# A change to a kernel

A Trainium2 kernel in Tile. Each change is traced through the code before it is run; then its result is given, and at the end why.

## The inputs

From the reference program:

~~~python
D_MODEL = 1024
BATCH = 1
SEQ = 2048
DEPTH = 1
CHUNK = 64
LRU_WIDTH = 512
LRU_HEADS = 8
LRU_HEAD_DIM = LRU_WIDTH // LRU_HEADS
LRU_CONV_WIDTH = 4
LRU_C = 8.0
GMLP_WIDTH = 512
GMLP_GROUPS = 4
GMLP_GROUP_DIM = GMLP_WIDTH // GMLP_GROUPS
GMLP_BLOCK = 128
MIX_WIDTH = LRU_WIDTH + GMLP_WIDTH
IN_COLS = 2 * LRU_WIDTH + 2 * GMLP_WIDTH
D_FF = 3 * D_MODEL
FFN_CONV_WIDTH = 3
N_MOD = 6
EPS = 1e-6
kernel_name = "hybrid_rglru_gmlp_convffn_block"
_first_inputs = setup_inputs
_narrow_inputs = setup_inputs
~~~

The reference program's inputs, by name, type and shape:

~~~text
x: float32 [1, 2048, 1024]
c: float32 [1, 1024]
w_ada: float32 [1, 1024, 6144]
b_ada: float32 [1, 6144]
g_mix_pre: float32 [1, 1024]
g_mix_post: float32 [1, 1024]
w_in: float32 [1, 1024, 2048]
conv_w: float32 [1, 4, 512]
conv_b: float32 [1, 512]
w_rgate: float32 [1, 8, 64, 64]
b_rgate: float32 [1, 8, 64]
w_igate: float32 [1, 8, 64, 64]
b_igate: float32 [1, 8, 64]
lru_a: float32 [1, 512]
v_norm_g: float32 [1, 512]
v_norm_b: float32 [1, 512]
w_spatial: float32 [1, 4, 128, 128]
b_spatial: float32 [1, 4, 128]
g_lru_out: float32 [1, 512]
g_gmlp_out: float32 [1, 512]
w_out: float32 [1, 1024, 1024]
g_ffn_pre: float32 [1, 1024]
g_ffn_post: float32 [1, 1024]
w_up: float32 [1, 1024, 6144]
ffn_conv_w: float32 [1, 3, 6144]
ffn_conv_b: float32 [1, 6144]
w_down: float32 [1, 3072, 1024]
~~~

## The kernel

This version passes the check below. Parts that the changes do not touch are left out, as marked.

~~~python
from contextlib import ExitStack
import numpy as np
import concourse.bass as bass
import concourse.tile as tile
from concourse import mybir
from concourse._compat import with_exitstack
from concourse.masks import make_identity
F32 = mybir.dt.float32
F32R = mybir.dt.float32r
AF = mybir.ActivationFunctionType
ALU = mybir.AluOpType
P = 128
D = 1024
SEQ = 2048
ND = D // P
TC = 512
NC = SEQ // TC
FT = 1024
NFC = SEQ // FT
NF = 24
GROUPS = [(0, 1), (1, 1), (2, 2), (4, 2), (6, 1), (7, 1)]
EPS = 1e-6
_COLS = [("c", 8), ("b_ada", 48), ("g_mix_pre", 8), ("g_mix_post", 8), ("conv_w", 16), ("conv_b", 4),
         ("b_rgate", 4), ("b_igate", 4), ("lru_a", 4), ("g_lru_out", 4), ("g_gmlp_out", 4),
         ("g_ffn_pre", 8), ("g_ffn_post", 8), ("ffn_conv_w", 144), ("ffn_conv_b", 48), ("v_norm_g", 4)]
_OFF = {}
# ... lines 27 to 30 left out
NCOL = _n
@with_exitstack
def block_kernel(ctx: ExitStack, tc: tile.TileContext, xt, cols, rows, wada, wada_r, win_k, win_s, win_v, wgate, wsp, wout, wup, wdown, out):
    nc = tc.nc
    const = ctx.enter_context(tc.tile_pool(name="const", bufs=1))
    tp = hp = ctx.enter_context(tc.tile_pool(name="tp", bufs=36))
    wp = ctx.enter_context(tc.tile_pool(name="wp", bufs=8))
    rw = ctx.enter_context(tc.tile_pool(name="rw", bufs=4))
    lp = ctx.enter_context(tc.tile_pool(name="lp", bufs=3))
    rp = ctx.enter_context(tc.tile_pool(name="rp", bufs=6))
    sp = ctx.enter_context(tc.tile_pool(name="sp", bufs=1))
    mixer_ps = ExitStack()
    ps = mixer_ps.enter_context(tc.tile_pool(name="ps", bufs=4, space=bass.MemoryType.PSUM))
    dram = ctx.enter_context(tc.tile_pool(name="dram", bufs=1, space=bass.MemoryType.DRAM))
    vec, act, pool, pe, sync = nc.vector, nc.scalar, nc.gpsimd, nc.tensor, nc.sync
    def t4(name):
        return tp.tile([P, 2, 512], F32, tag="t4", name=name)
    def y4(name):
        return tp.tile([P, 2, 512], F32R, tag="t4", name=name)
    def h4(name):
        return hp.tile([P, 2, 512], F32R, tag="t4", name=name)
    def psum(name):
        return ps.tile([P, 2, 512], F32, tag="ps", name=name)
    banks = []
    def bank(name):
        return banks[0].tile([P, 512], F32, tag="pf", name=name) if banks else psum(name)[:, 0]
    def bc2(ap):
        return ap.unsqueeze(1).broadcast_to([P, 2, 512])
    def ks(ts, k):
        return ts[k // 2][:, k % 2]
    bg = []
    def tick():
        for g in list(bg):
            try:
                next(g)
            except StopIteration:
                bg.remove(g)
    def drain(*gens):
        for g in gens or list(bg):
            for _ in g:
                pass
            if g in bg:
                bg.remove(g)
    def start(*gens):
        bg.extend(gens)
        return gens
    def wait(n):
        for _ in range(n):
            yield
    prm = const.tile([P, NCOL], F32, name="prm")
    sync.dma_start(out=prm, in_=cols)
    def col(name, j=0):
        o = _OFF[name] + j
        return prm[:, o:o + 1]
    def colr(name, j, n):
        o = _OFF[name] + j
        return prm[:, o:o + n]
    onesf = tp.tile([P, P], F32, tag="t4", name="onesf")
    vec.memset(onesf, 1.0 / D)
    onesD = const.tile([P, P], F32R, name="onesD")
    vec.tensor_copy(out=onesD, in_=onesf)
    ident = const.tile([P, P], F32, name="ident")
    make_identity(nc, ident)
    one = const.tile([P, 1], F32, name="one")
    vec.memset(one, 1.0)
    epst = const.tile([P, 1], F32, name="epst")
    vec.memset(epst, EPS)
    mhalf = const.tile([P, 4], F32, name="mhalf")
    pool.memset(mhalf, -0.5)
    x2d = dram.tile([NFC, P, ND, FT], F32, name="x2d")
    gd = dram.tile([NFC, P, NF, FT], F32, name="gd")
    o2d = dram.tile([2, P, 4, 2, 512], F32, name="o2d")
    def split(hi, lo, src, eng, leng=None):
        if eng == "act":
            act.copy(out=hi, in_=src)
        elif eng == "pool":
            pool.tensor_scalar(out=hi, in0=src, scalar1=1.0, scalar2=0.0, op0=ALU.mult, op1=ALU.add)
        else:
            vec.tensor_copy(out=hi, in_=src)
        (leng or vec).tensor_tensor(out=lo, in0=src, in1=hi.bitcast(F32), op=ALU.subtract)
    def weight(src, shape, name, eng="act", leng=None, mk=None, ahead=200, mkraw=None):
        with tc.high_priority(offset=ahead):
            raw = mkraw(f"{name}_r") if mkraw else rw.tile(shape, F32, tag="wraw", name=f"{name}_r")
            sync.dma_start(out=raw, in_=src)
            if mk is None:
                hi = wp.tile(shape, F32R, tag="w", name=f"{name}_h")
                lo = wp.tile(shape, F32R, tag="w", name=f"{name}_l")
            else:
                hi, lo = mk(shape, f"{name}_h"), mk(shape, f"{name}_l")
            split(hi, lo, raw, eng, leng)
        return hi, lo
    kept = {}
    def weight_once(key, src, shape, name, leng):
        if key in kept:
            with tc.high_priority(offset=200):
                hi = wp.tile(shape, F32R, tag="w", name=f"{name}_h")
                lo = wp.tile(shape, F32R, tag="w", name=f"{name}_l")
# ... lines 128 to 131 left out
        kept[key] = [dram.tile(shape, F32, name=f"kept_{key[0]}{key[1]}_{q}") for q in range(2)]
# ... lines 133 to 135 left out
    def h_like(shape, name):
        return hp.tile(shape, F32R, tag="t4", name=name)
    def mm3(out, w, m, first, last):
        (wh, wl), (mh, ml) = w, m
        pe.matmul(out=out, lhsT=wh, rhs=mh, start=first, stop=False)
        pe.matmul(out=out, lhsT=wh, rhs=ml, start=False, stop=False)
        pe.matmul(out=out, lhsT=wl, rhs=mh, start=False, stop=last)
    def mm3x2(outs, w, ms, first, last):
        (wh, wl) = w
        for o, (mh, ml) in zip(outs, ms):
            pe.matmul(out=o, lhsT=wh, rhs=mh, start=first, stop=False)
            pe.matmul(out=o, lhsT=wh, rhs=ml, start=False, stop=False)
        for o, (mh, ml) in zip(outs, ms):
            pe.matmul(out=o, lhsT=wl, rhs=mh, start=False, stop=last)
    def rms_split(ssum, name, n=512):
        with tc.high_priority(offset=100):
            shl = y4(f"{name}_hl")
            split(shl[:, 0, :n], shl[:, 1, :n], ssum, "dve")
        return shl
    def rms_bcast(shl, scale, name, tag="r2", bufs=2, n=512):
        pt = bank(f"{name}_m")
        for q in range(2):
            pe.matmul(out=pt[:, :n], lhsT=onesD, rhs=shl[:, q, :n], start=(q == 0), stop=(q == 1))
        r = rp.tile([P, 512], F32, tag="r", name=f"{name}_r")
        with tc.high_priority(offset=100):
            act.activation(out=r[:, :n], in_=pt[:, :n], func=AF.Sqrt, scale=scale, bias=epst)
            vec.reciprocal(out=r[:, :n], in_=r[:, :n])
        return r
    class SumSq:
        def __init__(self, name, eng=None):
            self.acc, self.name, self.n, self.eng = None, name, 0, eng or pool
        def add(self, t):
            s = t4(f"{self.name}_s{self.n}")
            self.n += 1
            act.activation(out=s, in_=t, func=AF.Square)
            if self.acc is None:
                self.acc = s
            else:
                self.eng.tensor_tensor(out=self.acc, in0=self.acc, in1=s, op=ALU.add)
        def done(self):
            a = self.acc
            vec.tensor_tensor(out=a[:, 0], in0=a[:, 0], in1=a[:, 1], op=ALU.add)
            return rms_split(a[:, 0], self.name)
    def load_x(src, c, j, name, mk=None):
        x = mk(f"{name}_{j}") if mk else lp.tile([P, 2, 512], F32, tag="ld", name=f"{name}_{j}")
        sync.dma_start(out=x, in_=src[c // 2, :, 2 * j:2 * j + 2, (c % 2) * 512:(c % 2) * 512 + 512])
        return x
    rx = {}
    h = {}
    def x_rms(c, late=2):
        q = SumSq(f"n{c}")
        for j in range(4):
            q.add(load_x(xt, c, j, f"xq{c}"))
            yield
        yield
        hl = q.done()
        yield from wait(late)
        rx[c] = rms_bcast(hl, 1.0, f"n{c}", "rr", 4)
    def build_h(src, c, hl, s, sh, name):
        hi, lo = hl
        r = rx[c]
        for j in range(4):
            x = load_x(src, c, j, name)
            hi.append(h4(f"{name}hi{j}"))
            lo.append(h4(f"{name}lo{j}"))
            for b in range(2):
                d = 2 * j + b
                vec.scalar_tensor_tensor(out=x[:, b], in0=x[:, b], scalar=s[:, d:d + 1], in1=r, op0=ALU.mult, op1=ALU.mult)
                act.activation(out=hi[j][:, b], in_=x[:, b], func=AF.Identity, bias=sh[:, d:d + 1])
            for b in range(2):
                d = 2 * j + b
                vec.scalar_tensor_tensor(out=lo[j][:, b], in0=x[:, b], scalar=sh[:, d:d + 1], in1=hi[j][:, b].bitcast(F32), op0=ALU.add, op1=ALU.subtract)
            yield
    cact = const.tile([P, 8], F32, name="cact")
    act.activation(out=cact, in_=colr("c", 0, 8), func=AF.Silu)
    modc = const.tile([P, 48], F32, name="modc")
    modv = modc.rearrange("p (m k) -> p m k", k=8)
    bav = colr("b_ada", 0, 48).rearrange("p (m k) -> p m k", k=8)
    def ada_task(m, pause=0):
        acc = tp.tile([P, 8, P], F32, tag="t4", name=f"ada_m{m}")
        flat = acc.rearrange("p k c -> p (k c)")
        for kt in range(8):
            w = lp.tile([P, 8 * P], F32, tag="ld", name=f"wada_{m}_{kt}")
            sync.dma_start(out=w, in_=wada_r[m - 2, kt])
            if kt == 0:
                vec.tensor_scalar(out=flat, in0=w, scalar1=cact[:, 0:1], scalar2=None, op0=ALU.mult)
            else:
                vec.scalar_tensor_tensor(out=flat, in0=w, scalar=cact[:, kt:kt + 1], in1=flat, op0=ALU.mult, op1=ALU.add)
            yield from wait(1 + pause)
        yield from wait(5)
        o = modv[:, m]
        for q in range(2):
            pt = bank(f"adaps_m{m}_{q}").rearrange("p (b c) -> p b c", c=P)
            for kb in range(4):
                pe.transpose(out=pt[:, kb], in_=acc[:, 4 * q + kb], identity=ident)
            vec.tensor_reduce(out=o[:, 4 * q:4 * q + 4], in_=pt, axis=mybir.AxisListType.X, op=ALU.add)
        vec.tensor_tensor(out=o, in0=o, in1=bav[:, m], op=ALU.add)
    sm = const.tile([P, 8], F32, name="sm")
    shm = modc[:, 0:8]
    gm = const.tile([P, 8], F32, name="gm")
    sf = const.tile([P, 8], F32, name="sf")
    shf = modc[:, 24:32]
    gf = const.tile([P, 8], F32, name="gf")
    tails = const.tile([P, NC, 4, 3], F32, name="tails")
    hlast = const.tile([P, NC, 4], F32, name="hlast")
    m8sp = const.tile([P, 4], F32, name="m8sp")
    p4sp = const.tile([P, 4], F32, name="p4sp")
    def softplus():
        la = colr("lru_a", 0, 4)
        e1, e2, e3, e4, spl = [const.tile([P, 4], F32, name=f"spt{i}") for i in range(5)]
        vec.scalar_tensor_tensor(out=e1, in0=la, scalar=-1.0, in1=la, op0=ALU.mult, op1=ALU.max)
        act.activation(out=e2, in_=e1, func=AF.Exp, scale=-1.0)
        vec.tensor_scalar(out=e3, in0=e2, scalar1=2.0, scalar2=None, op0=ALU.add)
        vec.reciprocal(out=e3, in_=e3)
        vec.tensor_tensor(out=e2, in0=e2, in1=e3, op=ALU.mult)
        vec.tensor_tensor(out=e3, in0=e2, in1=e2, op=ALU.mult)
        nt = 9
        vec.tensor_scalar(out=e4, in0=e3, scalar1=1.0 / (2 * nt + 1), scalar2=1.0 / (2 * nt - 1), op0=ALU.mult, op1=ALU.add)
        for n in range(nt - 2, -1, -1):
            vec.tensor_tensor(out=e4, in0=e4, in1=e3, op=ALU.mult)
            vec.tensor_scalar(out=e4, in0=e4, scalar1=1.0 / (2 * n + 1), scalar2=None, op0=ALU.add)
        vec.tensor_tensor(out=e4, in0=e4, in1=e2, op=ALU.mult)
        vec.tensor_scalar(out=e1, in0=la, scalar1=-1.0, scalar2=0.0, op0=ALU.mult, op1=ALU.max)
        vec.scalar_tensor_tensor(out=spl, in0=e4, scalar=2.0, in1=e1, op0=ALU.mult, op1=ALU.add)
        vec.tensor_scalar(out=m8sp, in0=spl, scalar1=-8.0, scalar2=None, op0=ALU.mult)
        vec.tensor_scalar(out=p4sp, in0=spl, scalar1=4.0, scalar2=None, op0=ALU.mult)
    cm = {}
    def mixer_consts():
        graw = lp.tile([P, 8, P], F32, tag="ld", name="graw")
        sync.dma_start(out=graw, in_=wgate)
        ghi = tp.tile([P, 8, P], F32R, tag="t4", name="ghi")
        glo = tp.tile([P, 8, P], F32R, tag="t4", name="glo")
        split(ghi, glo, graw, "pool")
        vb = lp.tile([P, 2, 512], F32, tag="ld", name="vb")
        sync.dma_start(out=vb, in_=rows.partition_broadcast(P))
        bw = t4("bw")
        sync.dma_start(out=bw[:, 1], in_=wsp)
        wsT = bw[:, 1].rearrange("p (g i) -> p g i", i=P)
        vec.memset(wsT[64:P, :, 0:64], 0.0)
        pt = psum("bsp")
        for g in range(4):
            pe.matmul(out=pt[:, 0, g * P:(g + 1) * P], lhsT=vb[:, 0, g * P:(g + 1) * P], rhs=wsT[:, g], start=True, stop=True)
        vec.tensor_tensor(out=bw[:, 0], in0=pt[:, 0], in1=vb[:, 1], op=ALU.add)
        cm.update(ghi=ghi, glo=glo, bsp=bw[:, 0], wsT=wsT)
    Y, HU = {}, {}
    last = {}
    def zmm(c, out, w, k):
        hi, lo = h[c]
        mm3(out, (w[0][:, k], w[1][:, k]), (ks(hi, k), ks(lo, k)), k == 0, k == 7)
    def zblock(c, b, out):
        w = weight_once(("s", b), win_s[b], [P, 8, P], f"win{c}_{b}", pool if b % 2 else vec)
        for k in range(8):
            zmm(c, out, w, k)
    def lru_conv(c, blk, pb, ab):
        w = [col("conv_w", t * 4 + blk) for t in range(4)]
        act.activation(out=ab, in_=pb, func=AF.Identity, scale=w[3], bias=col("conv_b", blk))
        for t, s in ((2, 1), (1, 2), (0, 3)):
            vec.scalar_tensor_tensor(out=ab[:, s:], in0=pb[:, :512 - s], scalar=w[t], in1=ab[:, s:], op0=ALU.mult, op1=ALU.add)
        if c < NC - 1:
            vec.tensor_copy(out=tails[:, c, blk], in_=pb[:, 509:512])
        if c > 0:
            tl = tails[:, c - 1, blk]
            for t, s in ((2, 1), (1, 2), (0, 3)):
                vec.scalar_tensor_tensor(out=ab[:, :s], in0=tl[:, 3 - s:], scalar=w[t], in1=ab[:, :s], op0=ALU.mult, op1=ALU.add)
# ... lines 300 to 313 left out
    def lru_scan(c):
        H = HU[c][0]
# ... lines 316 to 335 left out
    def lru_gate_out(c, j, pt):
        g = t4(f"gg{c}_{j}")
        last["gelu"] = act.activation(out=g, in_=pt, func=AF.Gelu_apprx_tanh)
        return g
    def v_proj(c):
# ... lines 341 to 354 left out
        V = []
# ... lines 356 to 360 left out
    def v_norm(c, V):
        st = sp.tile([P, 4, 6], F32, tag="bst", name=f"bst{c}")
        ag = sp.tile([P, 4, 2], F32, tag="bag", name=f"bag{c}")
        rv = sp.tile([P, 4], F32, tag="rv", name=f"rv{c}")
# ... lines 365 to 367 left out
        vec.tensor_scalar(out=rv, in0=ag[:, :, 1], scalar1=EPS, scalar2=None, op0=ALU.add)
        pool.tensor_tensor(out=rv, in0=rv, in1=mhalf, op=ALU.pow)
        nm = sp.tile([P, 4], F32, tag="nm", name=f"nm{c}")
        vec.scalar_tensor_tensor(out=nm, in0=ag[:, :, 0], scalar=-1.0, in1=rv, op0=ALU.mult, op1=ALU.mult)
# ... lines 372 to 389 left out
    def mixer_z(c, first=None):
        gates = []
        if first is None:
            A = []
            for j in range(2):
                pt = psum(f"lx{c}_{j}")
                a = t4(f"xc{c}_{j}")
                for b in range(2):
                    zblock(c, 2 * j + b, pt[:, b])
                    if b:
                        for e in range(2):
                            lru_conv(c, 2 * j + e, pt[:, e], a[:, e])
                    tick()
                A.append(a)
                gates.append(lru_gates(c, j, a))
                next(gates[j])
            G = []
        else:
            A, G = first
            for j in range(2):
                gates.append(lru_gates(c, j, A[j]))
                next(gates[j])
        V = v_proj(c)
        for j in range(len(G), 2):
            pt = psum(f"lg{c}_{j}")
            for b in range(2):
                zblock(c, 4 + 2 * j + b, pt[:, b])
                tick()
            G.append(lru_gate_out(c, j, pt))
        for g in gates:
            for _ in g:
                pass
        with tc.issue_after(last["gate"].ins):
            v_norm(c, V)
        lru_scan(c)
        U = HU[c][1]
        for j in range(2):
            pool.tensor_tensor(out=HU[c][0][j], in0=HU[c][0][j], in1=G[j], op=ALU.mult)
        for j in range(2):
            pt = psum(f"u{c}_{j}")
            for b in range(2):
                zblock(c, 8 + 2 * j + b, pt[:, b])
                tick()
            u = t4(f"uu{c}_{j}")
            act.activation(out=u, in_=pt, func=AF.Gelu_apprx_tanh)
            U.append(u)
        spatial(c, V, U)
    def norm_scale(c, late=2):
        qs = []
        for tiles, name in zip(HU[c], (f"rl{c}", f"rg{c}")):
            qs.append(SumSq(name))
            for t in tiles:
                qs[-1].add(t)
            yield
        hls = [q.done() for q in qs]
        yield from wait(late)
        rs = [rms_bcast(hl, 2.0, f"r{n}{c}") for n, hl in zip("lg", hls)]
        yield
        for tiles, gname, r in zip(HU[c], ("g_lru_out", "g_gmlp_out"), rs):
            for j in range(2):
# ... lines 450 to 452 left out
                yield
    def norm_split(c):
        Y[c] = []
        mk = y4 if c == NC - 1 else h4
        for tiles, name in zip(HU[c], (f"rl{c}", f"rg{c}")):
            for j in range(2):
                yt = mk(f"{name}h{j}"), mk(f"{name}l{j}")
                split(yt[0], yt[1], tiles[j], "act")
                Y[c].append(yt)
                yield
    def mixer_norm(c, late=2):
        yield from norm_scale(c, late)
        yield from norm_split(c)
    def mixer_out(c, late=False):
        Yt = Y[c]
        O = []
        q = SumSq(f"rp{c}")
        for j in range(4):
            pt = psum(f"o{c}_{j}")
            for b in range(2):
                wh, wl = weight_once(("o", 2 * j + b), wout[2 * j + b], [P, 8, P], f"wout{c}_{j}_{b}", pool if b else vec)
                for k in range(8):
                    mm3(pt[:, b], (wh[:, k], wl[:, k]), (Yt[k // 2][0][:, k % 2], Yt[k // 2][1][:, k % 2]), k == 0, k == 7)
                tick()
            o = t4(f"oo{c}_{j}")
            act.copy(out=o, in_=pt)
            q.add(o)
            if late:
                sync.dma_start(out=o2d[c - 2, :, j], in_=o)
            else:
                O.append(o)
        return O, q
    rlate = {}
    def late_rms(c, q):
        hl = q.done()
        yield
        rlate[c] = rms_bcast(hl, 1.0, f"rp{c}")
    def late_post(c):
        r = rlate[c]
        q = SumSq(f"rq{c}")
        for j in range(4):
            x = load_x(xt, c, j, f"xr{c}")
            o = t4(f"ol{c}_{j}")
            sync.dma_start(out=o, in_=o2d[c - 2, :, j])
            for b in range(2):
                vec.scalar_tensor_tensor(out=o[:, b], in0=o[:, b], scalar=gm[:, 2 * j + b:2 * j + b + 1], in1=r, op0=ALU.mult, op1=ALU.mult)
            vec.tensor_tensor(out=o, in0=o, in1=x, op=ALU.add)
            sync.dma_start(out=x2d[c // 2, :, 2 * j:2 * j + 2, (c % 2) * 512:(c % 2) * 512 + 512], in_=o)
            q.add(o)
            yield
        hl = q.done()
        yield
        rq[c] = hl
    rq = {}
    def mixer_post(c, O, q):
        yield
        hl = q.done()
        yield from wait(2)
        r = rms_bcast(hl, 1.0, f"rp{c}")
        q = SumSq(f"rq{c}")
        for j in range(4):
            x = load_x(xt, c, j, f"xr{c}")
            for b in range(2):
                o = O[j][:, b]
                vec.scalar_tensor_tensor(out=o, in0=o, scalar=gm[:, 2 * j + b:2 * j + b + 1], in1=r, op0=ALU.mult, op1=ALU.mult)
            pool.tensor_tensor(out=O[j], in0=O[j], in1=x, op=ALU.add)
            sync.dma_start(out=x2d[c // 2, :, 2 * j:2 * j + 2, (c % 2) * 512:(c % 2) * 512 + 512], in_=O[j])
            q.add(O[j])
            yield
        yield
        hl = q.done()
        yield from wait(6)
        rx[c] = rms_bcast(hl, 1.0, f"rq{c}", "rr", 4)
    def h_task(c, rms=True):
        if rms:
            yield from x_rms(c)
            yield
        h[c] = ([], [])
        yield from build_h(xt, c, h[c], sm, shm, f"x{c}")
    wk, adat, acc0, adap = {}, {}, {}, {}
    def first_ada(kb, n):
        adat[kb] = []
        o = sum(2 * m for k, m in GROUPS if k < kb)
        for q in range(2 * n):
            t = t4(f"ada{kb}_{q}")
            sync.dma_start(out=t, in_=wada[o + q].rearrange("p (a c) -> p a c", a=2))
            t = t.rearrange("p a c -> p (a c)").rearrange("p (t c) -> p t c", c=256 * n)
            adat[kb] += [t[:, i] for i in range(4 // n)]
    def first_acc(kb, n, kts):
        for kt in kts:
            w = adat[kb][kt]
            if kb not in acc0:
                acc0[kb] = t4(f"acc0_{kb}")[:, 0, :256 * n]
                vec.tensor_scalar(out=acc0[kb], in0=w, scalar1=cact[:, kt:kt + 1], scalar2=None, op0=ALU.mult)
            else:
                vec.scalar_tensor_tensor(out=acc0[kb], in0=w, scalar=cact[:, kt:kt + 1], in1=acc0[kb], op0=ALU.mult, op1=ALU.add)
    def first_pe(kb, kts):
        adap[kb] = psum(f"adap{kb}")
        for kt in kts:
            for m in range(2):
                pe.matmul(out=adap[kb][:, m, 0:1], lhsT=adat[kb][kt][:, m * P:(m + 1) * P], rhs=cact[:, kt:kt + 1], start=(kt == kts[0]), stop=False)
        for m in range(2):
            pe.matmul(out=adap[kb][:, m, 0:1], lhsT=acc0[kb][:, m * P:(m + 1) * P], rhs=one, start=False, stop=True)
    def first_tr(kb, n):
        adap[kb] = psum(f"adap{kb}")
        for i in range(2 * n):
            last["tr"] = pe.transpose(out=adap[kb][:, 0, i * P:(i + 1) * P], in_=acc0[kb][:, i * P:(i + 1) * P], identity=ident)
    def first_mod(kb, n, half):
        o, bias = modv[:, 0:2, kb:kb + n], bav[:, 0:2, kb:kb + n]
        if half:
            vec.tensor_tensor(out=o, in0=adap[kb][:, :, 0:1], in1=bias, op=ALU.add)
        else:
            vec.tensor_reduce(out=o, in_=adap[kb][:, 0, 0:256 * n].rearrange("p (m k c) -> p m k c", k=n, c=P), axis=mybir.AxisListType.X, op=ALU.add)
            vec.tensor_tensor(out=o, in0=o, in1=bias, op=ALU.add)
        vec.scalar_tensor_tensor(out=sm[:, kb:kb + n], in0=modc[:, 8 + kb:8 + kb + n], scalar=1.0, in1=colr("g_mix_pre", kb, n), op0=ALU.add, op1=ALU.mult)
    def first_w(kb):
        raw = t4(f"wk{kb}_r").rearrange("p a c -> p (a c)")[:, :6 * P].rearrange("p (b c) -> p b c", c=P)
        sync.dma_start(out=raw, in_=win_k[kb])
        wk[kb] = [raw]
    def first_wsplit(kb):
        w = [wp.tile([P, 8, P], F32R, tag="w", name=f"wk{kb}_{t}")[:, :6] for t in ("whi", "wlo")]
        split(*w, wk[kb][0], "act", pool)
        wk[kb] = w
    def first_xr(kb, eng):
        x = ks(x0, kb)
        eng.tensor_tensor(out=x, in0=x, in1=rx[0], op=ALU.mult)
    def first_h(kb):
        if kb % 2 == 0:
            hi.append(h4(f"x0hi{kb}"))
            lo.append(h4(f"x0lo{kb}"))
        x = ks(x0, kb)
        act.activation(out=x, in_=x, func=AF.Identity, scale=sm[:, kb:kb + 1], bias=shm[:, kb:kb + 1])
        act.copy(out=ks(hi, kb), in_=x)
    def first_lo(kb):
        vec.tensor_tensor(out=ks(lo, kb), in0=ks(x0, kb), in1=ks(hi, kb).bitcast(F32), op=ALU.subtract)
    def first_z(kb, bs):
        for b in bs:
            w = wk[kb]
            mm3(fp[b // 2][:, b % 2], (w[0][:, b], w[1][:, b]), (ks(hi, kb), ks(lo, kb)), kb == 0, kb == 7)
    def first_z_after(kb):
        with tc.issue_after(last["tr"].ins):
            first_z(kb, range(6))
    def ahead(f, *a):
        with tc.high_priority(offset=40):
            f(*a)
# ... lines 598 to 608 left out
    for j, x in enumerate(x0):
        sq.append(hp.tile([P, 2, 512], F32, tag="t4", name=f"n0_s{j}"))
        act.activation(out=sq[j], in_=x, func=AF.Square)
    vec.tensor_tensor(out=sq[1], in0=sq[1], in1=sq[0], op=ALU.add)
    vec.tensor_tensor(out=sq[1], in0=sq[1], in1=sq[2], op=ALU.add)
    vec.tensor_tensor(out=sq[3][:, 0], in0=sq[3][:, 0], in1=sq[3][:, 1], op=ALU.add)
# ... lines 615 to 617 left out
    rx[0] = rp.tile([P, 512], F32, tag="r", name="n0_r")
    act.activation(out=rx[0], in_=n0[:, 0], func=AF.Sqrt, scale=1.0, bias=epst)
    vec.reciprocal(out=rx[0], in_=rx[0])
# ... lines 621 to 646 left out
    ahead(first_tr, 2, 2)
    ahead(first_mod, 2, 2, False)
    first_z_after(1)
    ahead(first_wsplit, 2)
# ... lines 651 to 655 left out
    first_z(2, range(6))
    ahead(first_xr, 4, pool)
    ahead(first_xr, 5, pool)
    ahead(first_lo, 3)
    ahead(first_acc, 4, 2, range(2, 8))
    ahead(first_tr, 4, 2)
    ahead(first_mod, 4, 2, False)
    first_z_after(3)
    ahead(first_wsplit, 4)
# ... lines 665 to 669 left out
    first_z(4, range(6))
    ahead(first_xr, 6, pool)
    ahead(first_xr, 7, pool)
    ahead(first_lo, 5)
    ahead(first_acc, 6, 1, range(3, 8))
    ahead(first_tr, 6, 1)
    ahead(first_mod, 6, 1, False)
    first_z_after(5)
    ahead(first_wsplit, 6)
# ... lines 679 to 682 left out
    ahead(first_tr, 7, 1)
    ahead(first_mod, 7, 1, False)
    first_z_after(6)
    ahead(first_wsplit, 7)
# ... lines 687 to 692 left out
    for j in range(2):
        a = t4(f"xc0_{j}")
        for b in range(2):
            lru_conv(0, 2 * j + b, fp[j][:, b], a[:, b])
        A0.append(a)
    G0 = [lru_gate_out(0, 0, fp[2])]
    ht = start(h_task(1))
    for _ in range(2):
        tick()
    m2, = start(ada_task(2, 2))
    mixer_z(0, (A0, G0))
    drain(*ht)
    for c in range(1, NC):
        nt = start(mixer_norm(0) if c == 1 else norm_split(c - 1))
        xr = start(x_rms(c + 1, 8)) if c + 1 < NC else ()
        mixer_z(c)
        drain(*xr, *nt)
        if c == 1:
            m3, = start(ada_task(3, 1))
        if c == 2:
            m4, = start(ada_task(4, 1))
        if c + 1 < NC:
            ht = start(h_task(c + 1, False), norm_scale(c, 3))
            O, q = mixer_out(c - 1)
            drain(*ht)
            if c == 1:
                drain(m2)
                vec.tensor_tensor(out=gm, in0=modc[:, 16:24], in1=colr("g_mix_post", 0, 8), op=ALU.mult)
            start(mixer_post(c - 1, O, q))
    drain()
    vec.scalar_tensor_tensor(out=sf, in0=modc[:, 32:40], scalar=1.0, in1=colr("g_ffn_pre", 0, 8), op0=ALU.add, op1=ALU.mult)
    H2 = {}
    PLAIN = 2
    hs = dram.tile([NFC, 2, 4, P, 2, 512], F32, name="hs")
    wkd = dram.tile([NF, 7, P, 2, 4, P], F32, name="wkd")
    def put(C, i, o, x):
        hl = h4(f"h{o}_{C}{i}h"), h4(f"h{o}_{C}{i}l")
        split(hl[0], hl[1], x, "act")
        H2.setdefault(C, {}).setdefault(o, [None, None])[i] = hl
    def normed(C, t, j, name):
        x = load_x(x2d, 2 * C + t, j, name)
        for b in range(2):
            d = 2 * j + b
            vec.scalar_tensor_tensor(out=x[:, b], in0=x[:, b], scalar=sf[:, d:d + 1], in1=rx[2 * C + t], op0=ALU.mult, op1=ALU.mult)
            act.activation(out=x[:, b], in_=x[:, b], func=AF.Identity, bias=shf[:, d:d + 1])
        return x
    def h2_plain(C, i):
        for q, (o, t, j) in enumerate((("11", 0, i), ("12", 0, i + 2), ("21", 1, i), ("22", 1, i + 2))):
            x = normed(C, t, j, f"xf{C}{i}{o}")
            put(C, i, o, x)
            act.dma_start(out=hs[C, i, q], in_=x)
            yield
    def h2_sums(C, i, get, plain=()):
        a21 = get(1, i, "21")
        a22 = get(1, i + 2, "22")
        if plain:
            put(C, i, "22", a22)
        yield
        vec.tensor_tensor(out=a22, in0=a22, in1=a21, op=ALU.add)
        put(C, i, "s1", a22)
        yield
        a11 = get(0, i, "11")
        if plain:
            put(C, i, "11", a11)
        yield
        vec.tensor_tensor(out=a22, in0=a22, in1=a11, op=ALU.subtract)
        put(C, i, "s2", a22)
        yield
        vec.tensor_tensor(out=a11, in0=a11, in1=a21, op=ALU.subtract)
        put(C, i, "s3", a11)
        yield
        a12 = get(0, i + 2, "12")
        if plain:
            put(C, i, "12", a12)
        yield
        vec.tensor_tensor(out=a12, in0=a12, in1=a22, op=ALU.subtract)
        put(C, i, "s4", a12)
    def from_store(C, i):
        def get(t, j, o):
            x = lp.tile([P, 2, 512], F32, tag="ld", name=f"hs{C}{i}{o}")
            sync.dma_start(out=x, in_=hs[C, i, ("11", "12", "21", "22").index(o)])
            return x
        return get
    def from_x2(C, i):
        return lambda t, j, o: normed(C, t, j, f"xf{C}{i}{o}")
    ftails = const.tile([P, 2 * NF, 2], F32, name="ftails")
    def f_tile(name):
        return tp.tile([P, FT], F32, tag="t4", name=name)
    def e_tile(name):
        return rp.tile([P, 512], F32, tag="r", name=name)
    def piece(src, name):
        t = wp.tile([P, 2, 4, P], F32R, tag="w", name=name)
        split(t[:, 0], t[:, 1], src, "act")
        return t
    def conv(C, blk, R):
        a = f_tile(f"a{C}_{blk}")
        w = [col("ffn_conv_w", t * 48 + blk) for t in range(3)]
        act.activation(out=a, in_=R, func=AF.Identity, scale=w[2], bias=col("ffn_conv_b", blk))
        for t, s in ((1, 1), (0, 2)):
            vec.scalar_tensor_tensor(out=a[:, s:], in0=R[:, :FT - s], scalar=w[t], in1=a[:, s:], op0=ALU.mult, op1=ALU.add)
        if C == 0:
            act.copy(out=ftails[:, blk], in_=R[:, FT - 2:FT])
        else:
            for t, s in ((1, 1), (0, 2)):
                vec.scalar_tensor_tensor(out=a[:, :s], in0=ftails[:, blk, 2 - s:], scalar=w[t], in1=a[:, :s], op0=ALU.mult, op1=ALU.add)
        return a
    def raw_up(C, f):
        wg, wv = [rw.tile([P, 8, P], F32, tag="wraw", name=f"wu{q}{C}_{f}") for q in "gv"]
        sync.dma_start(out=wg, in_=wup[f])
        sync.dma_start(out=wv, in_=wup[NF + f])
        return wg[:, :4], wg[:, 4:], wv[:, :4], wv[:, 4:]
    PIECES = ("11", "t1", "t2", "21", "22", "t3", "t4")
    def up_weights(C, f):
        n = f"{C}_{f}"
        w = {}
        if C == 1 and f >= PLAIN:
            with tc.high_priority(offset=200):
                for q, k in enumerate(PIECES):
                    if q % 3 == 2:
                        w[k] = rw.tile([P, 2, 4, P], F32R, tag="wraw", name=f"wr{k}_{n}")
                    else:
                        w[k] = wp.tile([P, 2, 4, P], F32R, tag="w", name=f"w{k}_{n}")
                    sync.dma_start(out=w[k].bitcast(F32), in_=wkd[f, q])
            return w
        with tc.high_priority(offset=200):
            b11, b21, b12, b22 = raw_up(C, f)
            t = lp.tile([P, 2, 4, P], F32, tag="ld", name=f"wt{n}")
            t2, t1 = t[:, 0], t[:, 1]
            w["11"] = piece(b11, f"w11_{n}")
            pool.tensor_tensor(out=t1, in0=b12, in1=b11, op=ALU.subtract)
            w["t1"] = piece(t1, f"wt1_{n}")
            pool.tensor_tensor(out=t2, in0=b22, in1=t1, op=ALU.subtract)
            w["t2"] = piece(t2, f"wt2_{n}")
            w["21"] = piece(b21, f"w21_{n}")
            pool.tensor_tensor(out=b12, in0=b22, in1=b12, op=ALU.subtract)
            w["22"] = piece(b22, f"w22_{n}")
            w["t3"] = piece(b12, f"wt3_{n}")
            pool.tensor_tensor(out=t2, in0=b21, in1=t2, op=ALU.subtract)
            w["t4"] = piece(t2, f"wt4_{n}")
        if C == 0:
            for q, k in enumerate(PIECES):
                sync.dma_start(out=wkd[f, q], in_=w[k].bitcast(F32))
        return w
    def prod(C, pt, a, w, first=True, last=True, more=False):
        for k in range(4):
            hi, lo = H2[C][a][k // 2]
            wh, wl, mh, ml = w[:, 0, k], w[:, 1, k], hi[:, k % 2], lo[:, k % 2]
            pe.matmul(out=pt, lhsT=wh, rhs=mh, start=first and not more and k == 0, stop=False, skip_group_check=more)
            pe.matmul(out=pt, lhsT=wh, rhs=ml, start=False, stop=False, skip_group_check=more)
            pe.matmul(out=pt, lhsT=wl, rhs=mh, start=False, stop=last and k == 3, skip_group_check=more)
    def gated(C, f, v, g):
        act.activation(out=g, in_=g, func=AF.Gelu_apprx_tanh)
        vec.tensor_tensor(out=g, in0=g, in1=v, op=ALU.mult)
        sync.dma_start(out=gd[C, :, f], in_=g)
    def up_plain(C, f):
        n = f"{C}_{f}"
        with tc.high_priority(offset=200):
            b11, b21, b12, b22 = raw_up(C, f)
            w = {k: piece(b, f"w{k}_{n}") for k, b in (("12", b12), ("22", b22), ("11", b11), ("21", b21))}
        R = []
        for c in "21":
            r = f_tile(f"R{c}{n}")
            for t in range(2):
                pt = bank(f"up{c}{t}{n}")
                prod(C, pt, f"{t + 1}1", w["1" + c], last=False)
                prod(C, pt, f"{t + 1}2", w["2" + c], first=False)
                act.copy(out=r[:, 512 * t:512 * t + 512], in_=pt)
            R.append(conv(C, NF * (c == "2") + f, r))
            tick()
        gated(C, f, *R)
    def up_pair(C, f):
        n = f"{C}_{f}"
        w = up_weights(C, f)
        pa = bank(f"upa{n}")
        prod(C, pa, "11", w["11"])
        m1 = e_tile(f"m1{n}")
        act.copy(out=m1, in_=pa)
        pc = bank(f"upc{n}")
        prod(C, pc, "s1", w["t1"])
        m5 = e_tile(f"m5{n}")
        act.copy(out=m5, in_=pc)
        yield
        prod(C, pa, "s2", w["t2"], more=True)
        x0 = e_tile(f"x0{n}")
        act.copy(out=x0, in_=pa)
        Rg, Rv = f_tile(f"Rg{n}"), f_tile(f"Rv{n}")
        pb = bank(f"upb{n}")
        prod(C, pb, "12", w["21"])
        vec.tensor_tensor(out=Rg[:, :512], in0=pb, in1=m1, op=ALU.add)
        prod(C, pc, "s4", w["22"], more=True)
        vec.tensor_tensor(out=Rv[:, :512], in0=pc, in1=x0, op=ALU.add)
        prod(C, pa, "s3", w["t3"], more=True)
        vec.tensor_tensor(out=Rv[:, 512:], in0=pa, in1=m5, op=ALU.add)
        v = conv(C, NF + f, Rv)
        yield
        prod(C, pa, "22", w["t4"], more=True)
        act.copy(out=Rg[:, 512:], in_=pa)
        g = conv(C, f, Rg)
        gated(C, f, v, g)
    def up_phase(C, f0, on=lambda f: None):
        before = None
        for f in range(f0, NF):
            on(f)
            g = up_pair(C, f)
            next(g)
            if before:
                drain(before)
            next(g)
            before = g
            tick()
        drain(before)
    done = []
    def down(C, t):
        n = f"{C}{t}"
        sl = slice(512 * t, 512 * t + 512)
        pts = {}
        G, W = {}, {}
        def operands(f):
            if f % 2 == 0:
                with tc.high_priority(offset=150):
                    raw = rw.tile([P, 2, 512], F32, tag="wraw", name=f"gr{n}_{f}")
                    sync.dma_start(out=raw, in_=gd[C, :, f:f + 2, sl])
                    hl = [wp.tile([P, 2, 512], F32R, tag="w", name=f"g{q}{n}_{f}") for q in "hl"]
                    split(hl[0], hl[1], raw, "act")
                for b in range(2):
                    G[f + b] = hl[0][:, b], hl[1][:, b]
            W[f] = weight(wdown[f], [P, 8, P], f"wd{n}_{f}", ahead=150)
        def mm(f, d):
            if d not in pts:
                pts[d] = bank(f"dn{n}_{d}")
            wh, wl = W[f]
            mm3(pts[d], (wh[:, d], wl[:, d]), G[f], f == 0, f == NF - 1)
        O, acc = [], []
        end = C == NFC - 1 and t == 1
        def evict(d):
            if d % 2 == 0:
                O.append(t4(f"fo{n}_{d}"))
            acc.append(e_tile(f"fs{n}_{d}"))
            act.activation(out=acc[-1], in_=pts[d], func=AF.Square)
            o = O[-1][:, d % 2]
            if end and d % 2:
                vec.tensor_copy(out=o, in_=pts[d])
            else:
                act.copy(out=o, in_=pts[d])
            if d:
                vec.tensor_tensor(out=acc[0], in0=acc[0], in1=acc[-1], op=ALU.add)
        for f in range(2):
            operands(f)
            for d in range(7):
                mm(f, d)
            tick()
        while done:
            drain(done.pop(0))
        for f in range(2):
            mm(f, 7)
        for f in range(2, NF - 2):
            operands(f)
            for d in range(8):
                mm(f, d)
            tick()
        for f in range(NF - 2, NF):
            operands(f)
        for d in range(8):
            for f in range(NF - 2, NF):
                mm(f, d)
            evict(d)
            tick()
        hl = rms_split(acc[0], f"fr{n}")
        if end:
            copied = sync.dma_start(out=out[C, :, :, sl], in_=x2d[C, :, :, sl])
        def final():
            r = rms_bcast(hl, 1.0, f"fr{n}")
            yield
            for j in range(4):
                if not end:
                    xr = lp.tile([P, 2, 512], F32, tag="ld", name=f"fx{n}_{j}")
                    sync.dma_start(out=xr, in_=x2d[C, :, 2 * j:2 * j + 2, sl])
                for b in range(2):
                    o = O[j][:, b]
                    vec.scalar_tensor_tensor(out=o, in0=o, scalar=gf[:, 2 * j + b:2 * j + b + 1], in1=r, op0=ALU.mult, op1=ALU.mult)
                if end:
                    add = pool.dma_start(out=out[C, :, 2 * j:2 * j + 2, sl], in_=O[j], accum_op=ALU.add)
                    tc.add_manual_dep(add.ins, copied.ins.name, mybir.DependencyInfo(mybir.DependencyClass.Sync, mybir.DependencyReason.DATA), reason="residual in place")
                    continue
                vec.tensor_tensor(out=O[j], in0=O[j], in1=xr, op=ALU.add)
                sync.dma_start(out=out[C, :, 2 * j:2 * j + 2, sl], in_=O[j])
                yield
        done.append(final())
    def late_chunks():
        yield from late_rms(NC - 1, q3)
        for c in (NC - 2, NC - 1):
            yield
            yield from late_post(c)
            yield
            rx[c] = rms_bcast(rq[c], 1.0, f"rq{c}")
    nt = start(mixer_norm(NC - 1, 2))
    for _ in range(2):
        tick()
    nt += start(h2_plain(0, 0))
    O, q = mixer_out(NC - 2, True)
    drain(*nt)
    lt = start(late_rms(NC - 2, q))
    nt = start(h2_plain(0, 1), h2_sums(0, 0, from_store(0, 0)))
    O, q3 = mixer_out(NC - 1, True)
    drain(*lt, *nt)
    mixer_ps.close()
    banks.append(ctx.enter_context(tc.tile_pool(name="pf", bufs=8, space=bass.MemoryType.PSUM)))
    st = start(h2_sums(0, 1, from_store(0, 1)))
    for f in range(PLAIN):
        for _ in range(2):
            tick()
        up_plain(0, f)
    drain(*st)
    up_phase(0, PLAIN, lambda f: start(late_chunks()) if f == PLAIN + 1 else None)
    drain()
    for t in range(2):
        start(h2_sums(1, t, from_x2(1, t), True), *(() if t else (ada_task(5, 1),)))
        down(0, t)
        drain()
        if t == 0:
            vec.tensor_tensor(out=gf, in0=modc[:, 40:48], in1=colr("g_ffn_post", 0, 8), op=ALU.mult)
    up_phase(1, 0, lambda f: [drain(done.pop(0)) for _ in done[:]] if f == 1 else None)
    for t in range(2):
        down(1, t)
    for g in done:
        drain(g)
_OUTS = [((NFC, P, ND, FT), "float32")]
def _layout(i):
    a = {k: np.asarray(v) for k, v in i.items()}
    x = a["x"][0]
    r = {}
    r["xt"] = x.reshape(NFC, FT, ND, P).transpose(0, 3, 2, 1)
    def cc(v):
        return np.asarray(v).reshape(-1, P).T
    parts = {"c": a["c"][0]}
    for k, _ in _COLS[1:]:
        parts[k] = a[k][0].reshape(-1)
    r["cols"] = np.concatenate([cc(parts[k]) for k, _ in _COLS], axis=1)
    r["rows"] = np.stack([a["v_norm_b"][0], a["b_spatial"][0].reshape(-1)], axis=0)
    w = a["w_ada"][0].reshape(8, P, 6, 8, P)
    first = []
    for kb, n in GROUPS:
        t = w[:, :, 0:2, kb:kb + n].transpose(1, 0, 2, 3, 4).reshape(P, 2 * n, 1024)
        first += [t[:, q] for q in range(2 * n)]
    first = np.stack(first, axis=0)
    rest = w[:, :, 2:].reshape(8, P, 4, D).transpose(2, 0, 1, 3)
    r["wada"] = first
# ... lines 1040 to 1044 left out
    g = np.zeros((2, 4, 2, 64, 2, 64), np.float32)
    for q, k in enumerate(("w_rgate", "w_igate")):
        wg = a[k][0].reshape(4, 2, 64, 64)
        for s in range(2):
# ... lines 1049 to 1052 left out
    r["wup"] = a["w_up"][0].reshape(8, P, 48, P).transpose(2, 1, 0, 3)
    r["wdown"] = a["w_down"][0].reshape(NF, P, ND, P)
    return {k: np.ascontiguousarray(v) for k, v in r.items()}
_ARGS = ["xt", "cols", "rows", "wada", "wada_r", "win_k", "win_s", "win_v", "wgate", "wsp", "wout", "wup", "wdown"]
def kernel(**inputs):
    import concourse.bacc as _bacc
    import concourse.tile as _tile
    from concourse import mybir as _mybir
    from concourse.bass_utils import run_bass_kernel_spmd as _run
    nc = _bacc.Bacc("TRN2", target_bir_lowering=False, num_devices=1, dynamic_dma_scratch_size=2048)
    lay = _layout(inputs)
    arrays, args = {}, []
    for name in _ARGS:
        a = lay[name]
        arrays[f"in_{name}_dram"] = a
        args.append(nc.dram_tensor(f"in_{name}_dram", a.shape, _mybir.dt.from_np(a.dtype), kind="ExternalInput").ap())
    for i, (shape, dtype) in enumerate(_OUTS):
        dt = _mybir.dt.from_np(np.dtype(dtype))
        args.append(nc.dram_tensor(f"out_{i}_dram", shape, dt, kind="ExternalOutput").ap())
    with _tile.TileContext(nc, schedule_with_timeline_sim=True) as tc:
        block_kernel(tc, *args)
    r = _run(nc, [arrays], core_ids=[0])
# ... lines 1075 to 1077 left out
~~~

## The check

Each version is built for the chip and then run in the instruction-level simulator with its race detector on. The run must end, and the outputs must be finite and agree with the reference within bounds. A version can fail by a data race, a semaphore race, a deadlock, NaN or inf, wrong values, a read of memory that it has not written, or a refusal by the build. The simulator fills memory that was never written with NaN and refuses most reads of bytes that still belong to an earlier tile. Tile gives a tile its slot at its first write; tiles of one tag take their slots in the order in which the code first writes them, while other ready work may be reordered; a deadlock over slots is found when the kernel is built.

## Change 1, to the kernel above

~~~diff
--- before.py
+++ after.py
@@ -224,11 +224,15 @@
             yield from wait(1 + pause)
         yield from wait(5)
         o = modv[:, m]
-        for q in range(2):
-            pt = bank(f"adaps_m{m}_{q}").rearrange("p (b c) -> p b c", c=P)
-            for kb in range(4):
-                pe.transpose(out=pt[:, kb], in_=acc[:, 4 * q + kb], identity=ident)
-            vec.tensor_reduce(out=o[:, 4 * q:4 * q + 4], in_=pt, axis=mybir.AxisListType.X, op=ALU.add)
+        if banks:
+            pts = [bank(f"adaps_m{m}_{q}").rearrange("p (b c) -> p b c", c=P) for q in range(2)]
+        else:
+            pts = [psum(f"adaps_m{m}").rearrange("p q (b c) -> p (q b) c", c=P)]
+        n = 8 // len(pts)
+        for kb in range(8):
+            pe.transpose(out=pts[kb // n][:, kb % n], in_=acc[:, kb], identity=ident)
+        for q, pt in enumerate(pts):
+            vec.tensor_reduce(out=o[:, n * q:n * q + n], in_=pt, axis=mybir.AxisListType.X, op=ALU.add)
         vec.tensor_tensor(out=o, in0=o, in1=bav[:, m], op=ALU.add)
     sm = const.tile([P, 8], F32, name="sm")
     shm = modc[:, 0:8]
@@ -475,7 +479,8 @@
                     mm3(pt[:, b], (wh[:, k], wl[:, k]), (Yt[k // 2][0][:, k % 2], Yt[k // 2][1][:, k % 2]), k == 0, k == 7)
                 tick()
             o = t4(f"oo{c}_{j}")
-            act.copy(out=o, in_=pt)
+            with tc.high_priority(offset=60 if late else 0):
+                act.copy(out=o, in_=pt)
             q.add(o)
             if late:
                 sync.dma_start(out=o2d[c - 2, :, j], in_=o)
@@ -703,7 +708,7 @@
     mixer_z(0, (A0, G0))
     drain(*ht)
     for c in range(1, NC):
-        nt = start(mixer_norm(0) if c == 1 else norm_split(c - 1))
+        nt = start(mixer_norm(0, 4) if c == 1 else norm_split(c - 1))
         xr = start(x_rms(c + 1, 8)) if c + 1 < NC else ()
         mixer_z(c)
         drain(*xr, *nt)
@@ -747,29 +752,33 @@
         a22 = get(1, i + 2, "22")
         if plain:
             put(C, i, "22", a22)
+        else:
+            a11 = get(0, i, "11")
+            a12 = get(0, i + 2, "12", True)
         yield
         vec.tensor_tensor(out=a22, in0=a22, in1=a21, op=ALU.add)
         put(C, i, "s1", a22)
         yield
-        a11 = get(0, i, "11")
         if plain:
+            a11 = get(0, i, "11")
             put(C, i, "11", a11)
-        yield
+            yield
         vec.tensor_tensor(out=a22, in0=a22, in1=a11, op=ALU.subtract)
         put(C, i, "s2", a22)
         yield
         vec.tensor_tensor(out=a11, in0=a11, in1=a21, op=ALU.subtract)
         put(C, i, "s3", a11)
         yield
-        a12 = get(0, i + 2, "12")
         if plain:
+            a12 = get(0, i + 2, "12")
             put(C, i, "12", a12)
-        yield
+            yield
         vec.tensor_tensor(out=a12, in0=a12, in1=a22, op=ALU.subtract)
         put(C, i, "s4", a12)
     def from_store(C, i):
-        def get(t, j, o):
-            x = lp.tile([P, 2, 512], F32, tag="ld", name=f"hs{C}{i}{o}")
+        def get(t, j, o, other=False):
+            n = f"hs{C}{i}{o}"
+            x = t4(n) if other else lp.tile([P, 2, 512], F32, tag="ld", name=n)
             sync.dma_start(out=x, in_=hs[C, i, ("11", "12", "21", "22").index(o)])
             return x
         return get
@@ -902,28 +911,34 @@
             tick()
         drain(before)
     done = []
+    od = dram.tile([P, ND, 512], F32, name="od")
     def down(C, t):
         n = f"{C}{t}"
         sl = slice(512 * t, 512 * t + 512)
         pts = {}
         G, W = {}, {}
+        end = C == NFC - 1 and t == 1
+        by_dram = C == 0 and t == 1
+        last_f = 4 if end else 2
         def operands(f):
             if f % 2 == 0:
                 with tc.high_priority(offset=150):
                     raw = rw.tile([P, 2, 512], F32, tag="wraw", name=f"gr{n}_{f}")
                     sync.dma_start(out=raw, in_=gd[C, :, f:f + 2, sl])
-                    hl = [wp.tile([P, 2, 512], F32R, tag="w", name=f"g{q}{n}_{f}") for q in "hl"]
+                    if f >= NF - last_f and end:
+                        hl = [h4(f"g{q}{n}_{f}") for q in "hl"]
+                    else:
+                        hl = [wp.tile([P, 2, 512], F32R, tag="w", name=f"g{q}{n}_{f}") for q in "hl"]
                     split(hl[0], hl[1], raw, "act")
                 for b in range(2):
                     G[f + b] = hl[0][:, b], hl[1][:, b]
-            W[f] = weight(wdown[f], [P, 8, P], f"wd{n}_{f}", ahead=150)
+            W[f] = weight(wdown[f], [P, 8, P], f"wd{n}_{f}", ahead=150, mk=h_like if f >= NF - last_f and end else None)
         def mm(f, d):
             if d not in pts:
                 pts[d] = bank(f"dn{n}_{d}")
             wh, wl = W[f]
             mm3(pts[d], (wh[:, d], wl[:, d]), G[f], f == 0, f == NF - 1)
         O, acc = [], []
-        end = C == NFC - 1 and t == 1
         def evict(d):
             if d % 2 == 0:
                 O.append(t4(f"fo{n}_{d}"))
@@ -936,6 +951,8 @@
                 act.copy(out=o, in_=pts[d])
             if d:
                 vec.tensor_tensor(out=acc[0], in0=acc[0], in1=acc[-1], op=ALU.add)
+            if by_dram and d % 2:
+                sync.dma_start(out=od[:, d - 1:d + 1], in_=O[-1])
         for f in range(2):
             operands(f)
             for d in range(7):
@@ -945,32 +962,41 @@
             drain(done.pop(0))
         for f in range(2):
             mm(f, 7)
-        for f in range(2, NF - 2):
+        for f in range(2, NF - last_f):
             operands(f)
             for d in range(8):
                 mm(f, d)
             tick()
-        for f in range(NF - 2, NF):
+        for f in range(NF - last_f, NF):
             operands(f)
         for d in range(8):
-            for f in range(NF - 2, NF):
+            for f in range(NF - last_f, NF):
                 mm(f, d)
             evict(d)
             tick()
         hl = rms_split(acc[0], f"fr{n}")
         if end:
-            copied = sync.dma_start(out=out[C, :, :, sl], in_=x2d[C, :, :, sl])
+            copied = sync.dma_start(out=out[C, :, :4, sl], in_=x2d[C, :, :4, sl])
+            X = []
+            for j in range(2):
+                X.append(t4(f"fx{n}_{j}"))
+                sync.dma_start(out=X[j], in_=x2d[C, :, 4 + 2 * j:6 + 2 * j, sl])
         def final():
             r = rms_bcast(hl, 1.0, f"fr{n}")
             yield
             for j in range(4):
-                if not end:
+                if by_dram:
+                    O[j] = t4(f"fo{n}_{j}")
+                    sync.dma_start(out=O[j], in_=od[:, 2 * j:2 * j + 2])
+                if end and j > 1:
+                    xr = X[j - 2]
+                elif not end:
                     xr = lp.tile([P, 2, 512], F32, tag="ld", name=f"fx{n}_{j}")
                     sync.dma_start(out=xr, in_=x2d[C, :, 2 * j:2 * j + 2, sl])
                 for b in range(2):
                     o = O[j][:, b]
                     vec.scalar_tensor_tensor(out=o, in0=o, scalar=gf[:, 2 * j + b:2 * j + b + 1], in1=r, op0=ALU.mult, op1=ALU.mult)
-                if end:
+                if end and j < 2:
                     add = pool.dma_start(out=out[C, :, 2 * j:2 * j + 2, sl], in_=O[j], accum_op=ALU.add)
                     tc.add_manual_dep(add.ins, copied.ins.name, mybir.DependencyInfo(mybir.DependencyClass.Sync, mybir.DependencyReason.DATA), reason="residual in place")
                     continue
@@ -1011,7 +1037,8 @@
         drain()
         if t == 0:
             vec.tensor_tensor(out=gf, in0=modc[:, 40:48], in1=colr("g_ffn_post", 0, 8), op=ALU.mult)
-    up_phase(1, 0, lambda f: [drain(done.pop(0)) for _ in done[:]] if f == 1 else None)
+    up_phase(1, 0, lambda f: start(done.pop(0)) if f == 3 else None)
+    drain()
     for t in range(2):
         down(1, t)
     for g in done:
~~~

### Trace

1. The hunks, in order.
   - `ada_task`: eight transposes go into one two-bank `ps` tile, or into two `pf` banks, then the reduces.
   - `mixer_out`: a priority on the PSUM copy.
   - `mixer_norm(0, 4)`: two more waiting ticks.
   - `h2_sums` / `from_store`: without `plain`, `a11` and `a12` are fetched in the first step, `a12` into tag `t4`. Two yields move under `plain`.
   - `down`: DRAM tile `od`, `last_f`, end operands in `t4`, half of the last residual through `X`.
   - `up_phase(1, ...)`: `final` is started at f == 3 in the background, then `drain()`.

2. `ada_task`, mixer time. `psum` gives [P,2,512] F32, 4 KiB, two banks. `"p q (b c) -> p (q b) c"` merges evenly: the q step of 512 equals 4 x 128. kb = 0..3 fall in bank 0 and 4..7 in bank 1, so each transpose stays in one bank. The Trainium skill's PSUM page says that nothing in a packed bank of transposes accumulates, so repeated flag clearing is harmless. With one entry n = 8 and one reduce fills `o[:, 0:8]`.

3. `ada_task(5, 1)`, FFN time: `banks` is set, n = 4, two `pf` tiles. The generator yields 8 x 2 + 5 = 21 times, so tick 22 emits the transposes. `down(0, 0)` ticks twice, then 20 times for f = 2..21, so tick 22 comes with all eight `dn` banks held. Can both new banks be had? The d = 0 and d = 1 matmuls and their `evict` need no new `pf` tile, so they free two banks and the transposes follow. Closed by `evict(d)`.

4. The priority on `act.copy(out=o, in_=pt)` changes no operand. `mixer_norm(0, 4)` only delays `rms_bcast`; `drain(*nt)` still finishes it before `Y[0]` is used. The slot total there depends on left-out lines of `lru_gates`, `v_proj` and `spatial`, so it is not formed.

5. `h2_sums`, call forms. `from_x2` returns a three-argument lambda and is used only with `True`, where three arguments are passed. The four-argument call `get(0, i + 2, "12", True)` meets only `from_store`, whose `get` accepts `other`. The names `a11` and `a12` are bound on both paths.

6. `h2_sums`, slots. `lp` has `bufs=3` for tag `ld`. The non-plain path now takes `a21`, `a22`, `a11` at once: three of three. Who else uses `ld` then? `nt = start(h2_plain(0, 1), h2_sums(0, 0, from_store(0, 0)))` runs both in the background of `mixer_out(NC - 1, True)`, and `normed` calls `load_x(x2d, ...)` without `mk`, hence `ld`.

7. Ticks by hand.
   - Tick 1: `h2_plain` loads x1 (`ld`), puts "11" (two `t4` tiles) and stores it. `h2_sums` then loads a21 and a22 (slots 2 and 3), a11 (x1's slot after its release) and a12 (`t4`).
   - Tick 2: `h2_plain` loads x2, a fourth claimant on `ld`, and `put(C, i, "12", x)` writes two `t4` tiles. `h2_sums` then emits `a22 + a21` and `put "s1"`, two more `t4` tiles.
   - Tick 3: x3 and its put; then `a22 - a11` and `put "s2"`.
   - Tick 4: x4 and its put; then `a11 - a21` and `put "s3"`.

8. Can x2 get a slot by reordering later work forward? It needs a21, a22 or a11 released.
   - a21's last reader is `vec.tensor_tensor(out=a11, in0=a11, in1=a21, op=ALU.subtract)`. This overwrites a11, so it follows `a22 - a11`, which reads a11.
   - `a22 - a11` overwrites a22, so it follows both reads of a22 by `put(C, i, "s1", a22)`, the `act.copy` and the `vec` subtract in `split`.
   - Those write new `h4` tiles. The tiles of `put "12"` are `h4` tiles too, so they share tag `t4`, and they stand earlier in the code.
   - Tiles of one tag are first written in code order, so s1's tiles come after the "12" tiles, whose first write reads x2.
   The other two release later still: a11 after `put "s3"`, a22 after a12's subtraction.

9. The circle is x2's slot -> release of a21 -> `a11 - a21` -> `a22 - a11` -> `put "s1"` -> `put "12"` -> x2. Does a free `t4` slot break it? No: the link is the order of first writes, not the count of 36. The `t4` place of a12 spares a fourth `ld` tile within `h2_sums`, but does not spare one for `h2_plain`.

10. Cross-check against the version before. There a11 came at tick 3, after `put "s1"`; x2 and x3 turned over the third slot. At tick 4 x4 met a21, a22, a11, but `a22 - a11` and `a11 - a21` needed only s1 done, already ahead of x4, and no later `t4` tile. So a21 could be released. The early fetch of a11 is what closes the circle.

11. Remaining places.
   - `h2_sums(0, 1, ...)` runs beside `up_plain`, which uses no `ld`, so it has three slots and no rival.
   - `od[:, d - 1:d + 1]` is written for d = 1, 3, 5, 7 and read in `final` by `2 * j:2 * j + 2`: the same four pairs, all written before.
   - At the end `copied` covers rows 0..3, and the accumulating DMAs for j = 0, 1 wait on it by `add_manual_dep`. j = 2, 3 use `X[0]`, `X[1]`, rows 4..7, and write plainly.
   - `last_f = 4` runs f = 20..23 after f = 2..19, still with stop at NF - 1.
   - `final` at f == 3 holds one `r` of six while a pair needs about three; its ticks end it before `down(1, 0)`.

12. The only fault found is the slot circle of steps 7 to 9. It rests on data dependences and on order within a tag, so priorities do not avoid it. The forecast is that the build finds a deadlock over the `ld` slots, before any value is computed.

Verdict before the run: it deadlocks (chance of passing: 14 in 100).

### Result

The version deadlocked.

~~~text
DeadlockException: Deadlock detected!
Tile xf0112_3_4530 (needed by I-4531, InstDMACopy from kernel.py::181) is waiting for a slot of tag 'ld' of pool 'lp' (bufs=3); all of that tag's slots are held by hs0011_4492, hs0021_4488, hs0022_4490.
Tile w11_0_2_5084 (needed by I-5085, InstTensorCopy from kernel.py::105) is waiting for a slot of tag 'w' of pool 'wp' (bufs=8); all of that tag's slots are held by w11_0_0_4804, w11_0_1_4954, w12_0_0_4798, w12_0_1_4948, w21_0_0_4807, w21_0_1_4957, w22_0_0_4801, w22_0_1_4951.
Tile wug0_4_5360 (needed by I-5362, InstDMACopy from kernel.py::810) is waiting for a slot of tag 'wraw' of pool 'rw' (bufs=4); all of that tag's slots are held by wug0_2_5079, wug0_3_5207, wuv0_2_5080, wuv0_3_5208.
If the tiles on a line above must be live at the same time, raise bufs= for their tag or give some of them another tag.
  line 1099, in kernel: with _tile.TileContext(nc, schedule_with_timeline_sim=True) as tc:
~~~

## Trying a fix

Steps 7 to 9 already found this fault. The waiting `xf0112_3` is their x2, and `hs0021`, `hs0022` and `hs0011` are a21, a22 and a11 on the three `ld` slots. Only the early `a11` needs another tag; `t4` also keeps the early fetch.

~~~diff
--- before.py
+++ after.py
@@ -754,5 +754,5 @@
             put(C, i, "22", a22)
         else:
-            a11 = get(0, i, "11")
+            a11 = get(0, i, "11", True)
             a12 = get(0, i + 2, "12", True)
         yield
~~~

With a21 and a22 alone in `ld`, the third slot serves x1 to x4 in turn, so the circle opens. The risk is `t4`: when s3 is written, 8 `Y` tiles, 16 plain, 6 sums, a11, a12 and two of `mixer_out` make 34 of 36. At s4, a11 is free and the total is 36, as without the patch. In `up_plain` the count also stays within 36. The message names no `t4` waiter, but left-out lines could still hide a second fault. Chance of passing: 83 in 100.

The patched version passed the check.

The run confirms that the slot circle is gone and that the `t4` total fits; no chip ran the patched version. The patch cures the fault for the check: a21 can now be released. It holds one `t4` tile for as long as a11 is in use, and it keeps the early fetch. `h2_sums(0, 1, ...)` runs the same line; it had three `ld` slots and no rival, so there was no circle there to mend. No left-out line showed a second fault.

## Why change 1 failed

The rule comes from the statement of the check: tiles of one tag are first written in code order. A load can therefore wait for ever when the release of every holder of its tag depends on a tile that comes, in another tag's order, after a tile whose first write needs this load.

Before the change, the non-plain path loaded a11 only after `put(C, i, "s1", a22)`. x2 found a slot, so the "12" and s1 tiles could be written before a11 became a third lasting holder.

The other two waits in the message follow from this one. The `w` slots are held by the weights of `up_plain`, whose products read the "12" tiles, and the `wraw` slots are held by raw weights that wait for `w` slots.

On a chip. The build stops while the instructions are being ordered, so no program exists and nothing reaches a chip.

The trace in hindsight. The forecast was right, by the real cause. Steps 7 to 9 decided it, and they hold: four claimants on three `ld` slots, with the s1 tiles behind the "12" tiles. Recounted: 8 x 2 + 5 = 21 yields, 2 + 20 = 22 ticks, and the tick positions of x1 to x4; these hold as well. Step 4 left the mixer's slot total open because of left-out lines. The patched version keeps the changes of steps 2 to 5 and of `down` in step 11, and it passed, which settles those doubts for the check.

To carry over. When a load is hoisted in one of two interleaved generators that share a tag, list the tag's first writes in tick order, and for each waiting tile follow what frees its holders. Include order ties through other tags, such as `put` tiles in `t4`.
